# A change to a kernel

A Trainium2 kernel in Tile. Each change is traced through the code before it is run; then its result is given, and at the end why.

## The reference

~~~python
import numpy as np
def setup_inputs():
    batch, heads, seq, dim = 8, 12, 512, 64
    depth = int(np.log2(seq))
    return {
        "Q": np.random.randn(batch, heads, seq, dim).astype(np.float32),
        "K": np.random.randn(batch, heads, seq, dim).astype(np.float32),
        "V": np.random.randn(batch, heads, seq, dim).astype(np.float32),
    }
def reference(Q: np.ndarray, K: np.ndarray, V: np.ndarray) -> np.ndarray:
    batch, heads, seq, dim = Q.shape
    scale = 1.0 / np.sqrt(dim)
    mask = np.zeros((seq, seq))
    for i in range(seq):
        mask[i, i] = 1
        parent = i
        while parent > 0:
            parent = (parent - 1) // 2
            mask[i, parent] = 1
    scores = np.einsum('bhqd,bhkd->bhqk', Q, K) * scale
    scores = scores + (1 - mask) * (-1e9)
    weights = np.exp(scores - np.max(scores, axis=-1, keepdims=True))
    weights = weights / (np.sum(weights, axis=-1, keepdims=True) + 1e-10)
    return np.einsum('bhqk,bhkd->bhqd', weights, V).astype(np.float32)
import numpy as _np_drawn
_drawn = setup_inputs
def setup_inputs():
    _np_drawn.random.seed(105976188)
    return _drawn()
~~~

## The kernel

This version passes the check below.

~~~python
from contextlib import ExitStack
import numpy as np
import ml_dtypes
import concourse.bass as bass
import concourse.tile as tile
from concourse import bass_utils, mybir
from concourse._compat import with_exitstack
CODE = 2048.0
CODE_ROWS = 40
CODE_BITS = 16
NOUT = 10
BEHIND = 64
LANES = 8
COARSE = range(1, 12)
COARSE_K = range(1, 12)
BESIDE = {"K": range(3, 12), "Q": range(3, 12)}
K_BY_POOL = range(6, 12)
UNITS = (
    ("A", 0), ("B", 0), ("L", 3), ("L", 1), ("A", 3), ("B", 3),
    ("T", 0), ("T", 3), ("T", 2), ("T", 1),
    ("A", 2), ("B", 2), ("L", 0), ("L", 2), ("A", 1), ("B", 1),
)
ROWS = {"T": 0, "L": 32, "A": 64, "B": 96}
TOP = 6
TILE2 = (0, 12, 10, 2)
SELF = (2, 3, 2, 3)
ORDER = (2, 0, 3, 1)
PLACE = (1, 3, 0, 2)
def _psum_unit(u):
    return 9 * (u % 2) + u // 2
def _slot_layout(t):
    found = sorted((_psum_unit(u), ROWS[kind]) for u, (kind, s) in enumerate(UNITS) if s == t)
    return [r for _, r in found], [u for u, _ in found]
def _runs_layout(t):
    found = sorted(
        (u % 8 + 9 * (u < 8), ROWS[kind] // 32) for u, (kind, s) in enumerate(UNITS) if s == t
    )
    units, kinds = [p for p, _ in found], [k for _, k in found]
    for first in range(8):
        for x in range(-3, 4):
            for y in range(-3, 4):
                blocks = [first, first + y, first + x, first + x + y]
                if min(blocks) >= 0 and max(blocks) < 8 and [b % 4 for b in blocks] == kinds:
                    return units, (first, x, y)
    raise AssertionError(kinds)
def _nodes(u0):
    return np.concatenate(
        [4 * (ROWS[kind] + np.arange(32)) + t for kind, t in UNITS[u0:u0 + 4]]
    )
def _path(n):
    return [1.0 if c == "1" else -1.0 for c in bin(n + 1)[3:]]
def _mask_codes():
    k1 = np.zeros((64, 128), np.float32)
    q1 = np.zeros((64, 4, 128), np.float32)
    k2 = np.zeros((64, 128), np.float32)
    q2 = np.zeros((64, 4, 128), np.float32)
    for c, node in enumerate(_nodes(TOP)):
        path = _path(node)
        assert len(path) <= 7
        k1[:len(path), c] = np.array(path) * CODE
        k1[7, c] = -len(path) * CODE
    def bits(place):
        return np.array([1.0 if place >> n & 1 else -1.0 for n in range(5)])
    for c in range(128):
        block, place = divmod(c, 32)
        row = 5 * (block // 2)
        k2[row:row + 5, c] = bits(place) * CODE
        k2[10 + block, c] = CODE
    for t in range(4):
        for p in range(128):
            node = 4 * p + t
            path = _path(node)[:7]
            q1[:len(path), PLACE[t], p] = path
            q1[7, PLACE[t], p] = 1.0
            if p < 32:
                continue
            up = [node]
            while up[-1] > 0:
                up.append((up[-1] - 1) // 2)
            q2[10:14, PLACE[t], p] = -7.0
            tile_nodes = _nodes(TILE2[SELF[t] if p < 64 else t])
            found = [divmod(c, 32) for c in range(128) if tile_nodes[c] in up]
            assert len({block // 2 for block, _ in found}) == len(found)
            for block, place in found:
                row = 5 * (block // 2)
                q2[row:row + 5, PLACE[t], p] = bits(place)
                q2[10 + block, PLACE[t], p] = -5.0
    return np.concatenate([k1, q1.reshape(64, -1), k2, q2.reshape(64, -1)], axis=1)
EYE = ((0, 1, 2), (2, 3, 2), (6, -2, -1), (0, 3, 2), (1, 2, 1))
def _eye_twice():
    return np.concatenate([np.eye(128, dtype=np.float32)] * 2, axis=1)
@with_exitstack
def kernel_body(
    ctx: ExitStack,
    tc: tile.TileContext,
    Q: bass.AP,
    K: bass.AP,
    V: bass.AP,
    out: bass.AP,
):
    nc = tc.nc
    B, H, S, D = Q.shape
    P = nc.NUM_PARTITIONS
    assert S == 512 and D == 64 and P == 128 and (B * H) % 4 == 0
    scale = float(1.0 / np.sqrt(D))
    NH = B * H
    NQ = NH // 4
    NP = 2 * NQ
    KB, VB = 8, 16
    GP = KB // 2
    assert NH % VB == 0
    fp32 = mybir.dt.float32
    bf16 = mybir.dt.bfloat16
    AF = mybir.ActivationFunctionType
    ALU = mybir.AluOpType
    Qr = Q.rearrange("b h (p t) d -> p (b h) (t d)", t=4)
    Kr = K.rearrange("b h (p t) d -> p (b h) (t d)", t=4)
    Vr = V.rearrange("b h (p t) d -> p (b h) (t d)", t=4)
    Qc = Q.rearrange("b h (p s) d -> (b h p) (s d)", s=16)
    Kc = K.rearrange("b h (p s) d -> (b h p) (s d)", s=16)
    Or = out.rearrange("b h (p t) d -> p (b h) (t d)", t=4)
    perm_dram = nc.inline_tensor(_eye_twice().astype(ml_dtypes.bfloat16), name="tree_eye")
    code_dram = nc.inline_tensor(
        _mask_codes()[0:CODE_BITS].astype(ml_dtypes.bfloat16), name="tree_codes"
    )
    ctx.enter_context(tc.manual_schedule())
    consts = ctx.enter_context(tc.tile_pool(name="consts", bufs=1))
    loads = ctx.enter_context(tc.tile_pool(name="loads", bufs=3))
    beside = ctx.enter_context(tc.tile_pool(name="beside", bufs=2))
    vloads = ctx.enter_context(tc.tile_pool(name="vloads", bufs=3))
    work = ctx.enter_context(tc.tile_pool(name="work", bufs=2))
    etpool = ctx.enter_context(tc.tile_pool(name="etpool", bufs=3))
    small = ctx.enter_context(tc.tile_pool(name="small", bufs=4))
    opool = ctx.enter_context(tc.tile_pool(name="opool", bufs=NOUT))
    olast = ctx.enter_context(tc.tile_pool(name="olast", bufs=GP))
    psS = ctx.enter_context(tc.tile_pool(name="psS", bufs=1, space=bass.MemoryType.PSUM))
    psT = ctx.enter_context(tc.tile_pool(name="psT", bufs=1, space=bass.MemoryType.PSUM))
    psO = ctx.enter_context(tc.tile_pool(name="psO", bufs=1, space=bass.MemoryType.PSUM))
    ptile = consts.tile([P, 256], bf16)
    codes = consts.tile([P, 1280], bf16)
    qcoarse = consts.tile([P, 2, 4, 4, 32], bf16)
    mixed = consts.tile([P, 2, 4, 8, 4], bf16)
    first = {}
    for name, src in (("K", Kr), ("Q", Qr)):
        first[name] = olast.tile([P, 2, 4, D], fp32, name="ol")
    def first_load(eng, name, src):
        eng.dma_start(
            out=first[name][:, :, :, :].rearrange("p h t d -> p h (t d)"), in_=src[:, 0:2, :]
        )
    first_load(nc.sync, "K", Kr)
    nc.scalar.dma_start(out=ptile[:, :], in_=perm_dram.ap())
    first_load(nc.scalar, "Q", Qr)
    nc.vector.memset(codes[0:64, :], 0.0)
    nc.sync.dma_start(out=codes[0:CODE_BITS, :], in_=code_dram.ap())
    eye = ptile[:, 0:256]
    def eye_blocks(first, x, y, eye=eye):
        return bass.AP(
            eye.tensor, eye.offset + 32 * first,
            [list(eye.ap[0]), [32 * x, 2], [32 * y, 2], [1, 32]],
        )
    runs = [
        (units, eye_blocks(*blocks, mixed[:, :, :, :, :].rearrange("p n k r h -> p (n k r h)")))
        for units, blocks in map(_runs_layout, range(4))
    ]
    qperm, *perms = [eye_blocks(*e) for e in EYE]
    k1code = codes[:, 0:128]
    q1code = codes[:, 128:640]
    k2code = codes[:, 640:768]
    q2code = codes[:, 768:1280]
    idle = consts.tile([P, 512], bf16)
    nc.vector.memset(idle[:, :], 0.0)
    warm = small.tile([P, 1], fp32, name="warm")
    nc.vector.memset(warm[:, :], 0.0)
    nc.scalar.activation(out=warm[:, :], in_=warm[:, :], func=AF.Exp, scale=scale)
    nc.scalar.copy(out=codes[64:64 + CODE_ROWS, :], in_=codes[0:CODE_ROWS, :])
    NV = 2
    NE = 3
    vts, e2s = [], []
    for n in range(NE):
        e2_n = consts.tile([P, 2, 4, 128], bf16, name=f"e2_{n}")
        nc.vector.memset(e2_n[:, :, :, 0:32], 0.0)
        e2s.append(e2_n)
    for n in range(NV):
        vt_n = consts.tile([P, VB, 5, D + 2], bf16, name=f"vt{n}")
        nc.vector.memset(vt_n[:, :, :, D:D + 1], 1.0)
        vts.append(vt_n)
    def head(i, a):
        g, x = divmod(i, GP)
        return KB * g + GP * a + x if g in COARSE else 2 * i + a
    def eye_order():
        for n in range(2):
            src = eye[:, 0:128].rearrange("p (h k r) -> p k r h", h=4, k=4)
            nc.gpsimd.tensor_copy(out=mixed[:, n, :, :, :], in_=src)
    def code_order(rows):
        for n, code in enumerate((q1code, q2code)):
            src = code[rows:rows + CODE_ROWS, :].rearrange("r (t p x) -> r x t p", t=4, x=4)
            nc.gpsimd.tensor_copy(out=qcoarse[rows:rows + CODE_ROWS, n, :, :, :], in_=src)
    qsts, ksts, vsts = {}, {}, {}
    issued = {(name, h) for name in ("kst", "qst") for h in (0, 1)}
    qTs, kTs, kqps, obs, ets, ofs = {}, {}, {}, {}, {}, {}
    def load(kept, pool, name, size, src, h0, n):
        b = h0 // size
        issued.update((name, h) for h in range(h0, h0 + n))
        if b not in kept:
            kept[b] = pool.tile([P, size, 4, D], bf16, name=name)
        return nc.gpsimd.dma_start(
            out=kept[b][:, h0 % size:h0 % size + n, :, :].rearrange("p h t d -> p h (t d)"),
            in_=src[:, h0:h0 + n, :],
        )
    def load_coarse(kept, name, src, h0, n):
        assert n == KB
        issued.update((name, h) for h in range(h0, h0 + n))
        to = kept[h0 // KB] = loads.tile([P, 2, 16, D], bf16, name=name)
        return nc.gpsimd.dma_start(
            out=to[:, :, :, :].rearrange("p g s d -> p g (s d)"),
            in_=src[32 * h0:32 * (h0 + n), :].rearrange("(g r) c -> r g c", g=2),
        )
    def load_k(h0, n):
        if h0 // KB in COARSE_K:
            return load_coarse(ksts, "kst", Kc, h0, n)
        return load(ksts, loads, "kst", KB, Kr, h0, n)
    def load_q(h0, n):
        if h0 // KB in COARSE:
            return load_coarse(qsts, "qst", Qc, h0, n)
        return load(qsts, loads, "qst", KB, Qr, h0, n)
    def load_v(h0, n):
        return load(vsts, vloads, "vst", VB, Vr, h0, n)
    def spread(copy, o, part, h0, h1):
        vt, vst = vts[o % NV][:, :, :, :], vsts[o][:, :, :, :]
        assert all(("vst", VB * o + h) in issued for h in range(h0, h1))
        vt, vst = vt.bitcast(mybir.dt.uint32), vst.bitcast(mybir.dt.uint32)
        w = D // 2
        if part < 4:
            first, slot, step = ((2, 0, 3), (2, 2, -1), (1, 3, -3), (1, 1, 1))[part]
            src = vst[32:64, h0:h1, slot, :]
            src = bass.AP(
                src.tensor, src.offset, [list(src.ap[0]), list(src.ap[1]), [step * w, 2], [1, w]]
            )
            dst = vt[32 * part:32 * part + 32, h0:h1, first:first + 3:2, 0:w]
        elif part < 6:
            r = part - 4
            src = vst[64:128, h0:h1, r:3 + r:2, :]
            dst = vt[64 * r:64 * r + 64, h0:h1, 1 + r:4 + r:2, 0:w]
        else:
            j = part - 6
            src = vst[0:32, h0:h1, UNITS[TOP + j][1], :]
            dst = vt[32 * j:32 * j + 32, h0:h1, 0, 0:w]
        return copy(out=dst, in_=src)
    def spread_top(o, h0=0, h1=VB):
        for part in range(6, 10):
            spread(nc.gpsimd.tensor_copy, o, part, h0, h1)
        for part in ((), (4, 5), (4, 5), (4, 5, 2))[min(o, 3)]:
            spread(nc.gpsimd.tensor_copy, o, part, h0, h1)
    besides = {}
    def lay_beside(copy, name, g):
        kept = (ksts if name == "K" else qsts)[g]
        to = besides[name, g] = beside.tile([P, GP, 4, 2, D], bf16, name=f"{name}beside")
        dst = to[:, :, :, :, :].bitcast(mybir.dt.uint32)
        src = kept[:, :, :, :].bitcast(mybir.dt.uint32)
        if g not in COARSE:
            src = src.rearrange("p (x a) t w -> p x t a w", a=2)
        elif name == "Q" or g in COARSE_K:
            src = src.rearrange("p a s w -> p s a w")
        else:
            src = src.rearrange("p (a x) t w -> p (x t) a w", a=2)
        if g in COARSE:
            dst = dst.rearrange("p x t a w -> p (x t) a w")
        copy(out=dst, in_=src)
    def lay_q(g):
        lay_beside(nc.gpsimd.tensor_copy, "Q", g)
    def lay_early(g):
        lay_beside(nc.gpsimd.tensor_copy, "K", g)
    halves_of, every = [slice(64 * a, 64 * a + 64) for a in range(2)], slice(0, P)
    def turned(name, g, t, both, single):
        if g in BESIDE[name]:
            return [(every, both(besides[name, g]).rearrange("p a d -> p (a d)"))]
        return [(halves_of[a], single(a)) for a in range(2)]
    def transpose_one(dst, rows, units, src, perm):
        step = units[1] - units[0]
        if units[2] - units[1] == step:
            dst = dst[rows, units[0]:units[3] + 1:step, :]
        else:
            gap = units[2] - units[0]
            dst = dst[rows, units[0]:units[0] + 2 * gap, :].rearrange(
                "p (x y) c -> p x y c", x=2
            )[:, :, 0:2, :]
        nc.tensor.transpose(out=dst, in_=src, identity=perm)
    def transpose_keys(i, kqp, half):
        g, x = divmod(i, GP)
        assert all(("kst", head(i, a)) in issued for a in range(2))
        for t in range(4):
            for rows, src in turned(
                "K", g, t, lambda b: b[:, x, t, :, :], lambda a: ksts[g][:, head(i, a) % KB, t, :]
            ):
                transpose_one(kqp[:, half, :, :], rows, _slot_layout(t)[1], src, perms[t])
    def transpose_rows(i, x):
        g = i // GP
        for half in range(2):
            j = 2 * x + half
            for t, (units, perm) in enumerate(runs):
                for rows, src in turned(
                    "K", g, t, lambda b: b[:, j, t, :, :], lambda a: ksts[g][:, a, 4 * j + t, :]
                ):
                    dst = kqps[i][rows, half, units[0], :]
                    dst = bass.AP(
                        dst.tensor, dst.offset,
                        [list(dst.ap[0])] + [[32 * (u - units[0]), 2] for u in units[2:0:-1]] + [[1, 32]],
                    )
                    nc.tensor.transpose(out=dst, in_=src, identity=perm)
    def transpose_coarse(i):
        g, x = divmod(i, GP)
        kqps[i] = kqps[i - 1] if x == 3 else psT.tile([P, 2, 32, 32], bf16, name="kqp")
        if x < 2 and g in COARSE_K:
            assert all(("kst", h) in issued for h in range(KB * g, KB * g + KB))
            return transpose_rows(i, x)
        if x < 2:
            for half in range(2):
                transpose_keys(GP * g + 2 * x + half, kqps[i], half)
            return
        assert all(("qst", h) in issued for h in range(KB * g, KB * g + KB))
        for half in range(2):
            for y, t in enumerate(ORDER):
                four = 2 * x - 4 + half
                for rows, src in turned(
                    "Q", g, t, lambda b: b[:, four, t, :, :], lambda a: qsts[g][:, a, 4 * four + t, :]
                ):
                    u = 16 * half + y
                    dst = kqps[i][rows, x - 2, u:u + 13:4, :]
                    nc.tensor.transpose(out=dst, in_=src, identity=eye[:, 0:128])
    def transpose(i, halves=(0, 1)):
        g = i // GP
        if g in COARSE:
            return transpose_coarse(i)
        if 0 in halves:
            kqps[i] = psT.tile([P, 2, 32, 32], bf16, name="kqp")
            transpose_keys(i, kqps[i], 0)
        assert all(("qst", h) in issued for h in (2 * i, 2 * i + 1))
        for y, t in enumerate(ORDER if 1 in halves else ()):
            for rows, src in turned(
                "Q", g, t, lambda b: b[:, i % GP, t, :, :], lambda a: qsts[g][:, 2 * i % KB + a, t, :]
            ):
                units = [2 * y, 2 * y + 1, 2 * y + 9, 2 * y + 10]
                transpose_one(kqps[i][:, 1, :, :], rows, units, src, qperm)
    kqgs = {}
    def key_columns(i):
        whole = kqgs[i // GP][:, 0, :, :, :].rearrange("p x u c -> p (x u c)")
        return whole.rearrange("p (n j) -> p n j", j=16)
    def evac(i):
        g, x = divmod(i, GP)
        if x == 0 and g in COARSE_K:
            kqgs[g] = work.tile([P, 2, GP, 16, 32], bf16, name="kq")
        elif x == 0:
            kqgs[g] = work.tile([P, GP, 2, 16, 32], bf16, name="kq")
        if g in COARSE_K:
            dst = kqgs[g][:, 1, 2 * (x % 2):2 * (x % 2) + 2, :, :]
        elif g in COARSE:
            dst = kqgs[g][:, 2 * (x % 2):2 * (x % 2) + 2, x // 2, :, :]
        else:
            dst = kqgs[g][:, x, :, :, :]
        if g in COARSE and x >= 2:
            dst = kqgs[g][:, 1, :, :, :].rearrange("p k u c -> p (k u c)")
            src = kqps[i][:, :, :, :].rearrange("p k u c -> p (k u c)")
            return nc.vector.tensor_copy(out=dst, in_=src) if x == 3 else None
        if g in COARSE_K:
            src = kqps[i][:, :, 9, :]
            src = bass.AP(
                src.tensor, src.offset,
                [list(src.ap[0]), [-9 * 32, 2], [4, 64], [1024, 2], [1, 4]],
            )
            dst = key_columns(i)[:, :, 8 * x:8 * x + 8].rearrange("p (g n) (j h) -> p g n j h", g=2, j=2)
            return nc.vector.tensor_copy(out=dst, in_=src)
        src = kqps[i][:, :, 0:18, :]
        src = bass.AP(
            src.tensor, src.offset,
            [list(src.ap[0]), [1024, 2], [32, 8], [9 * 32, 2], [1, 32]],
        )
        nc.vector.tensor_copy(
            out=dst.rearrange("p k (x y) c -> p k x y c", y=2), in_=src
        )
    def keys(i, a, u):
        g, x = divmod(i, GP)
        if g in COARSE_K:
            whole = kqgs[g][64 * a:64 * a + 64, 0, :, :, :].rearrange("p x u c -> p (x u c)")
            return whole[:, 128 * u + x:128 * (u + 4):GP]
        return kqgs[g][64 * a:64 * a + 64, x, 0, u:u + 4, :].rearrange("p u c -> p (u c)")
    def columns(g, whole, lo, hi):
        whole = whole.rearrange("p (x c) -> p x c", x=4)
        if g in COARSE:
            return whole[:, :, lo // 4:hi // 4]
        return whole.rearrange("p x c -> p (x c)")[:, lo:hi]
    def queries(i, a, lo, hi):
        g, x = divmod(i, GP)
        rows = slice(64 * a, 64 * a + 64)
        if g in COARSE:
            every_four = kqgs[g][rows, 1, :, :, :] if g in COARSE_K else kqgs[g][rows, :, 1, :, :]
            return every_four[:, :, 4 * x:4 * x + 4, :].rearrange("p x t c -> p x (t c)")[
                :, :, lo // 4:hi // 4
            ]
        return kqgs[g][rows, x, 1, :, :].rearrange("p u c -> p (u c)")[:, lo:hi]
    def query_codes(i, a, n, lo, hi):
        g = i // GP
        rows = slice(64 * a, 64 * a + CODE_ROWS)
        if g in COARSE:
            whole = qcoarse[rows, n, :, :, :].rearrange("p x t c -> p (x t c)")
        else:
            whole = (q1code, q2code)[n][rows, :]
        return columns(g, whole, lo, hi)
    def scores1(i):
        g = i // GP
        sp = psS.tile([P, 2, 512], fp32, name="s1")
        for a in range(2):
            nc.tensor.matmul(
                out=columns(g, sp[:, a, :], 0, 512), lhsT=k1code[64 * a:64 * a + CODE_ROWS, :],
                rhs=query_codes(i, a, 0, 0, 512), start=True, stop=False,
            )
        for a in range(2):
            nc.tensor.matmul(
                out=columns(g, sp[:, a, :], 0, 512), lhsT=keys(i, a, TOP),
                rhs=queries(i, a, 0, 512), start=False, stop=True,
            )
        et = etpool.tile([P, 2, 4, 128], bf16, name="e1")
        if g in COARSE:
            dst = et[:, :, :, :].rearrange("p a t (c x) -> p a (t c) x", x=4)
            src = sp[:, :, :].rearrange("p a (x c) -> p a c x", x=4)
        else:
            dst = et[:, :, :, :].rearrange("p a t c -> p (a t c)")
            src = sp[:, :, :].rearrange("p a c -> p (a c)")
        nc.scalar.activation(out=dst, in_=src, func=AF.Exp, scale=scale)
        ets[i] = et
    def scores2(i):
        g = i // GP
        sp = psS.tile([P, 2, 4, 128], fp32, name="s2")
        flat = sp[:, :, :, :].rearrange("p a t c -> p a (t c)")
        for a in range(2):
            nc.tensor.matmul(
                out=columns(g, flat[:, a, :], 32, 512), lhsT=k2code[64 * a:64 * a + CODE_ROWS, :],
                rhs=query_codes(i, a, 1, 32, 512), start=True, stop=False,
            )
        for t, lo, hi in ((2, 32, 192), (0, 192, 256), (3, 288, 448), (1, 448, 512)):
            for a in range(2):
                nc.tensor.matmul(
                    out=columns(g, flat[:, a, :], lo, hi), lhsT=keys(i, a, TILE2[t]),
                    rhs=queries(i, a, lo, hi), start=False, stop=t == 1,
                )
        dst, src = e2s[i % NE][:, :, :, 32:128], sp[:, :, :, 32:128]
        if g in COARSE:
            src = sp[:, :, :, :].rearrange("p a x (t c) -> p a t c x", t=4)[:, :, :, 8:32, :]
            pieces = [
                (dst[:, a, :, :].rearrange("p t (c x) -> p t c x", x=4), src[:, a, :, :, :])
                for a in range(2)
            ]
        else:
            pieces = [
                (dst.rearrange("p a t c -> p (a t) c"), src.rearrange("p a t c -> p (a t) c"))
            ]
        for dst, src in pieces:
            nc.scalar.activation(out=dst, in_=src, func=AF.Exp, scale=scale)
    def values(i):
        if i < NP - 1:
            obs[i] = ob = psO.tile([P, 2, 512], fp32, name="ob")
        else:
            obs[i] = ob = psS.tile([P, 2, 512], fp32, name="s1")
        e1, e2, vt = ets[i], e2s[i % NE], vts[(2 * i // VB) % NV]
        def product(e, a, t, tile_v, lo=0, hi=128, **flags):
            nc.tensor.matmul(
                out=ob[lo:hi, a, 65 * t:65 * t + 65],
                lhsT=e[:, a, PLACE[t], lo:hi],
                rhs=vt[:, head(i, a) % VB, tile_v, 0:D + 1],
                **flags,
            )
        def halves(a):
            for t in (0, 1):
                product(e2, a, t, 1 + SELF[t], 0, 64, start=False, stop=t == 1)
                product(e2, a, t, 1 + t, 64, 128, start=False, stop=t == 1)
        for a in range(2):
            for t in range(4):
                product(e1, a, t, 0, start=t == 0, stop=False)
            for t in (2, 3):
                product(e2, a, t, 1 + t, start=False, stop=False)
            if i == NP - 1:
                halves(a)
        if i < NP - 1:
            for a in range(2):
                halves(a)
    def norm(i):
        g = i // GP
        if i >= NP - GP:
            ofs[i] = olast.tile([P, 2, 4, D], fp32, name="ol")
        elif i % GP == 0:
            ofs[g] = opool.tile([P, KB, 4, D], fp32, name="of")
        o4 = obs[i][:, :, 0:260].rearrange("p a (t c) -> p a t c", c=D + 1)
        rec = small.tile([P, 2, 4, 1], fp32, name="rec")
        first, last = head(i, 0) % KB, head(i, 1) % KB
        for a, n in ((0, 2),) if i < NP - 1 else ((0, 1), (1, 1)):
            nc.vector.reciprocal(out=rec[:, a:a + n, :, :], in_=o4[:, a:a + n, :, D:D + 1])
            if i >= NP - GP:
                dst = ofs[i][:, a:a + n, :, :]
            elif n == 2:
                dst = ofs[g][:, first:last + 1:last - first, :, :]
            nc.vector.tensor_tensor(
                out=dst,
                in0=o4[:, a:a + n, :, 0:D],
                in1=rec[:, a:a + n, :, :].to_broadcast([P, n, 4, D]),
                op=ALU.mult,
            )
    def store(eng, g):
        return eng.dma_start(
            out=Or[:, KB * g:KB * g + KB, :],
            in_=ofs[g][:, :, :, :].rearrange("p h t d -> p h (t d)"),
        )
    def store_pair(eng, i, a=0, n=2):
        h0, h1 = head(i, 0), head(i, 1)
        heads = slice(h0, h1 + 1, h1 - h0) if n == 2 else slice(head(i, a), head(i, a) + 1)
        return eng.dma_start(
            out=Or[:, heads, :],
            in_=ofs[i][:, a:a + n, :, :].rearrange("p h t d -> p h (t d)"),
        )
    def pool_program():
        K_BEFORE = {
            6: (load_k, 8 * KB, KB), 10: (spread_top, 5, 0, KB), 11: (store, nc.gpsimd, 5),
        }
        Q_BEFORE = {
            3: (load_k, 5 * KB, KB), 4: (load_k, 6 * KB, KB), 5: (spread_top, 3, 0, KB), 6: (spread_top, 3, KB, VB),
            9: (spread_top, 4, KB, VB), 10: (spread_top, 5, KB, VB),
        }
        ops = [
            (load_k, 2, 2), (load_q, 2, 2), (load_v, 0, 8), (load_k, 4, 4),
            (load_q, 4, 2), (load_q, 6, 2), (load_k, 8, 8), (load_q, 8, 8), (eye_order,),
            (load_v, 8, 8), (code_order, 0), (code_order, 64),
            (load_k, 16, 8), (load_q, 16, 8), (load_v, 16, 8),
            (load_k, 24, 8), (load_q, 24, 8), (load_v, 24, 8),
            (load_k, 32, 8), (spread_top, 0, KB, VB), (spread_top, 1, 0, KB),
            (load_v, 32, 8), (load_q, 32, 8), (load_k, 40, 8),
            (spread_top, 1, KB, VB),
        ]
        stored = 0
        for h in range(40, NH, KB):
            if h == 40:
                ops += [(load_v, h, KB), (load_q, h, KB)]
            else:
                ops += [(load_k, h, KB), (load_q, h, KB)]
            if h + KB < NH:
                ops.append((load_v, h + KB, KB))
            if h % VB == KB:
                ops.append((spread_top, h // VB, 0, KB))
            elif h >= 48:
                ops.append((spread_top, h // VB - 1, KB, VB))
            while KB * stored + KB + BEHIND <= h + KB:
                ops.append((store, nc.gpsimd, stored))
                stored += 1
        ops.append((spread_top, NH // VB - 1, KB, VB))
        ops += [(store, nc.gpsimd, q) for q in range(stored, NH // KB - 1)]
        ops += [(store_pair, nc.gpsimd, i) for i in (NP - 4, NP - 3)]
        for g in BESIDE["Q"]:
            if g in Q_BEFORE:
                ops.insert(ops.index(Q_BEFORE[g]), (lay_q, g))
                continue
            at = ops.index((load_q, KB * g, KB)) + 1
            behind = 0
            while behind < LANES:
                behind += {load_k: 1, load_q: 1, load_v: 1, store: 2, store_pair: 1}.get(ops[at][0], 0)
                at += 1
            ops.insert(at, (lay_q, g))
        for g in K_BY_POOL:
            before = K_BEFORE.get(g, (lay_q, g))
            ops.insert(ops.index(before), (lay_early, g))
        return ops
    def ready(op, i):
        f, args = op[0], op[1:]
        if f in (load_k, load_q):
            g = args[0] // KB - 3
            name = "K" if f is load_k else "Q"
            return (name, g) in besides if g in BESIDE[name] else done >= GP * (g + 1)
        if f in (code_order, eye_order):
            return True
        if f in (lay_q, lay_early):
            return done >= GP * (args[0] - 1)
        if f is load_v:
            return 2 * i >= args[0] + args[1] - 3 * VB
        if f is spread_top:
            return 2 * i >= VB * (args[0] + 1 - NV)
        if f is store_pair:
            return i > args[1]
        return i >= GP * (args[1] + 1)
    BY_VECTOR = {
        0: [(0, 0, 0, 8), (0, 7, 0, 8), (0, 2, 0, 8), (0, 6, 0, 8), (0, 9, 0, 4), (0, 3, 0, 8), (0, 8, 4, 8)],
        1: [(0, 4, 4, 8)],
        2: [(0, 1, 4, 8)],
        3: [(0, 4, 8, 16), (0, 5, 8, 16)],
        4: [(0, 3, 8, 16), (0, 0, 8, 16)],
        7: [(1, 1, 0, 8), (1, 3, 0, 8)],
        8: [(1, 0, 0, 8)],
        11: [(1, 1, 8, 16), (1, 3, 8, 16)],
        12: [(1, 0, 8, 16)],
        13: [(2, 2, 0, 8)],
        14: [(2, 3, 0, 8)],
        15: [(2, 0, 0, 8)],
        17: [(2, 2, 8, 16)],
        18: [(2, 3, 8, 16)],
        19: [(2, 0, 8, 16)],
    }
    BY_SCALAR = {
        0: [(0, 8, 0, 4), (0, 1, 0, 4), (0, 4, 0, 4), (0, 5, 0, 8)],
        2: [(0, 9, 4, 8)],
        4: [(0, 1, 8, 16), (0, 2, 8, 16)],
        8: [(1, 2, 0, 8)],
        12: [(1, 2, 8, 16)],
        15: [(2, 1, 0, 8)],
        18: [(2, 1, 8, 16)],
    }
    STEADY_VECTOR = {0: 0, 1: 1, 3: 3}
    STEADY_SCALAR = {}
    def spread_by(copy, table, steady, i):
        todo = list(table.get(i, []))
        for lead, h0 in ((4, 0), (0, 8)):
            o, j = divmod(i + lead, 8)
            if o >= 3 and o < NH // VB and j in steady:
                todo.append((o, steady[j], h0, h0 + 8))
        for args in todo:
            spread(copy, *args)
    program = pool_program()
    def pool(i):
        while program and ready(program[0], i):
            op = program.pop(0)
            op[0](*op[1:])
    def spin(name, n):
        pool, shape = (psS, [P, 2, 512]) if name == "s1" else (psO, [P, 2, 512])
        tile = pool.tile(shape, fp32, name=name)
        for _ in range(n):
            nc.tensor.matmul(
                out=tile[:, 0, :], lhsT=idle[:, 0:128], rhs=idle[:, :], start=True, stop=True
            )
    def lay_k(i):
        for g in BESIDE["K"]:
            if g not in K_BY_POOL and i == K_TURN.get(g, GP * g - 7):
                lay_beside(nc.vector.tensor_copy, "K", g)
    spin("s1", 9)
    for kept, name, src in ((ksts, "kst", "K"), (qsts, "qst", "Q")):
        kept[0] = loads.tile([P, KB, 4, D], bf16, name=name)
        nc.vector.tensor_copy(out=kept[0][:, 0:2, :, :], in_=first[src][:, :, :, :])
    TWICE = (9,)
    K_TURN = {3: 7, 4: 10, 5: 14}
    FIRST = ['XKSQ', 'SXXXKXQDVAT', 'SVATT', 'SVTT', 'STV', 'STVD']
    done = 1
    pool(-1)
    transpose(0)
    evac(0)
    valued = False
    for i in range(NP + 1):
        steps = FIRST[i] if i < len(FIRST) else "STVT" if i in TWICE else "SVT" if i == 8 else "STV"
        for n, step in enumerate(steps):
            if step == "S" and i < NP:
                scores1(i)
                scores2(i)
            if step == "V" and i >= 1:
                values(i - 1)
                norm(i - 1)
                valued = True
            if step == "T" and done < NP:
                transpose(done)
                evac(done)
                done += 1
                if "T" not in steps[n + 1:]:
                    lay_k(i)
            if step == "K":
                transpose(done, (0,))
            if step == "Q":
                transpose(done, (1,))
                evac(done)
                done += 1
            if step == "X":
                spin("s1" if valued else "ob", 2)
            if step == "D":
                spread_by(nc.vector.tensor_copy, BY_VECTOR, STEADY_VECTOR, i)
            if step == "A":
                spread_by(nc.scalar.copy, BY_SCALAR, STEADY_SCALAR, i)
        if "D" not in steps:
            spread_by(nc.vector.tensor_copy, BY_VECTOR, STEADY_VECTOR, i)
        if "A" not in steps:
            spread_by(nc.scalar.copy, BY_SCALAR, STEADY_SCALAR, i)
        if "T" not in steps:
            lay_k(i)
        pool(i)
        if i == NP - 1:
            store_pair(nc.sync, NP - 2)
    assert not program
    store_pair(nc.sync, NP - 1, 0, 1)
    store_pair(nc.scalar, NP - 1, 1, 1)
_INS = ['Q', 'K', 'V']
_OUTS = [((8, 12, 512, 64), 'float32')]
def kernel(**inputs):
    import numpy as _np
    import concourse.bacc as _bacc
    import concourse.tile as _tile
    from concourse import mybir as _mybir
    from concourse.bass_utils import run_bass_kernel_spmd as _run
    nc = _bacc.Bacc("TRN2", target_bir_lowering=False, num_devices=1)
    arrays, args = {}, []
    for name in _INS:
        a = _np.ascontiguousarray(inputs[name])
        if a.dtype.kind in "iu":
            a = a.astype(_np.int64)
        arrays[f"in_{name}_dram"] = a
        args.append(nc.dram_tensor(f"in_{name}_dram", a.shape, _mybir.dt.from_np(a.dtype), kind="ExternalInput").ap())
    for i, (shape, dtype) in enumerate(_OUTS):
        dt = _mybir.dt.from_np(_np.dtype(dtype))
        args.append(nc.dram_tensor(f"out_{i}_dram", shape, dt, kind="ExternalOutput").ap())
    with _tile.TileContext(nc) as tc:
        kernel_body(tc, *args)
    r = _run(nc, [arrays], core_ids=[0])
    got = tuple(r.results[0][f"out_{i}_dram"] for i in range(len(_OUTS)))
    return got[0]
~~~

## The check

Each version is built for the chip and then run in the instruction-level simulator with its race detector on. The run must end, and the outputs must be finite and agree with the reference within bounds. A version can fail by a data race, a semaphore race, a deadlock, NaN or inf, wrong values, a read of memory that it has not written, or a refusal by the build. The simulator fills memory that was never written with NaN and refuses most reads of bytes that still belong to an earlier tile. Tile gives a tile its slot at its first write; tiles of one tag take their slots in the order in which the code first writes them, while other ready work may be reordered; a deadlock over slots is found when the kernel is built.

## Change 1, to the kernel above

~~~diff
--- before.py
+++ after.py
@@ -630,57 +630,55 @@
             nc.tensor.matmul(
                 out=tile[:, 0, :], lhsT=idle[:, 0:128], rhs=idle[:, :], start=True, stop=True
             )
-    def lay_k(i):
-        for g in BESIDE["K"]:
-            if g not in K_BY_POOL and i == K_TURN.get(g, GP * g - 7):
-                lay_beside(nc.vector.tensor_copy, "K", g)
     spin("s1", 9)
     for kept, name, src in ((ksts, "kst", "K"), (qsts, "qst", "Q")):
         kept[0] = loads.tile([P, KB, 4, D], bf16, name=name)
         nc.vector.tensor_copy(out=kept[0][:, 0:2, :, :], in_=first[src][:, :, :, :])
-    TWICE = (9,)
-    K_TURN = {3: 7, 4: 10, 5: 14}
-    FIRST = ['XKSQ', 'SXXXKXQDVAT', 'SVATT', 'SVTT', 'STV', 'STVD']
-    done = 1
+    EARLY = "X K S Q S X6 K X Q D0 V A0 T D1 A1 S V A2 T T D2 S V T T D3 A3 S T V D4 A4 S T V D5"
+    TURNS = {7: 'S T L3 V', 8: 'S V T', 9: 'S T V T', 10: 'S T L4 V', 14: 'S T L5 V'}
+    done, scored, valued = 1, 0, 0
     pool(-1)
     transpose(0)
     evac(0)
-    valued = False
-    for i in range(NP + 1):
-        steps = FIRST[i] if i < len(FIRST) else "STVT" if i in TWICE else "SVT" if i == 8 else "STV"
-        for n, step in enumerate(steps):
-            if step == "S" and i < NP:
-                scores1(i)
-                scores2(i)
-            if step == "V" and i >= 1:
-                values(i - 1)
-                norm(i - 1)
-                valued = True
-            if step == "T" and done < NP:
-                transpose(done)
-                evac(done)
-                done += 1
-                if "T" not in steps[n + 1:]:
-                    lay_k(i)
-            if step == "K":
-                transpose(done, (0,))
-            if step == "Q":
-                transpose(done, (1,))
-                evac(done)
-                done += 1
-            if step == "X":
-                spin("s1" if valued else "ob", 2)
-            if step == "D":
-                spread_by(nc.vector.tensor_copy, BY_VECTOR, STEADY_VECTOR, i)
-            if step == "A":
-                spread_by(nc.scalar.copy, BY_SCALAR, STEADY_SCALAR, i)
-        if "D" not in steps:
-            spread_by(nc.vector.tensor_copy, BY_VECTOR, STEADY_VECTOR, i)
-        if "A" not in steps:
-            spread_by(nc.scalar.copy, BY_SCALAR, STEADY_SCALAR, i)
-        if "T" not in steps:
-            lay_k(i)
-        pool(i)
+    def step(token):
+        nonlocal done, scored, valued
+        kind, n = token[0], token[1:]
+        if kind == "S" and scored < NP:
+            scores1(scored)
+            scores2(scored)
+            scored += 1
+        if kind == "V" and valued < NP:
+            values(valued)
+            norm(valued)
+            valued += 1
+        if kind in "TK" and done < NP:
+            transpose(done, (0, 1) if kind == "T" else (0,))
+        if kind == "Q":
+            transpose(done, (1,))
+        if kind in "TQ" and done < NP:
+            evac(done)
+            done += 1
+        if kind == "X":
+            spin("s1" if valued else "ob", int(n or 2))
+        if kind == "D":
+            for args in BY_VECTOR.get(int(n), []):
+                spread(nc.vector.tensor_copy, *args)
+        if kind == "A":
+            for args in BY_SCALAR.get(int(n), []):
+                spread(nc.scalar.copy, *args)
+        if kind == "L":
+            lay_beside(nc.vector.tensor_copy, "K", int(n))
+    for token in EARLY.split():
+        step(token)
+        if token[0] in "STVQ":
+            pool(valued)
+    for i in range(scored, NP + 1):
+        turn = "S T V" if i not in TURNS else TURNS[i]
+        for token in turn.split():
+            step(token)
+        spread_by(nc.vector.tensor_copy, BY_VECTOR, STEADY_VECTOR, i)
+        spread_by(nc.scalar.copy, BY_SCALAR, STEADY_SCALAR, i)
+        pool(valued)
         if i == NP - 1:
             store_pair(nc.sync, NP - 2)
     assert not program
~~~

### Trace

1. The diff, in order.
   - `lay_k` is removed. Its VectorE copies into the `Kbeside` tag now come from tokens `L3`, `L4`, `L5`.
   - `FIRST`, `TWICE` and `K_TURN` become `EARLY` and `TURNS`. The counters become `done`, `scored`, `valued`.
   - `step(token)` dispatches S (tags `s1`, `s2`, `e1`, `e2_n`), V (`ob`, `of`/`ol`, `rec`), T/K/Q (`kqp`, `kq`), X (spin into `s1` or `ob`), and D/A (copies into `vt0`).
   - The early loop calls `pool(valued)` after each S, T, V, Q. The main loop runs from `scored` to NP, then `spread_by` and `pool(valued)`.

2. Counters by hand.
   - `EARLY` has six S tokens (pairs 0 to 5) and five V tokens (pairs 0 to 4).
   - `done` starts at 1. Two Q make 3, then T makes 4, TT 6, TT 8, T 9, T 10.
   - The old strings gave 2, 4, 6, 8, 9, 10 after i=0..5, with six score pairs and five value pairs. The totals agree.
   - The main loop starts at i=6 with `scored`=6, `valued`=5, so S handles pair i and V pair i-1. At i=48, S is skipped by `scored < NP` and V takes pair 47. This closes.

3. Do the L tokens keep the beside tiles right?
   - `BESIDE["K"]` is groups 3 to 11, and 6 to 11 belong to `K_BY_POOL`.
   - The remaining 3, 4, 5 were laid at i=7, 10, 14 after the T. The new turns say `'S T L3 V'`, `'S T L4 V'`, `'S T L5 V'`.
   - Group 3 is first transposed with `done`=12. `done` is 10 after `EARLY`, 11 after i=6, and 12 after the T of i=7, so L3 precedes the first transpose of pair 12 at i=8. This closes for L3.
   - Later turns: i=8 makes 13, i=9 makes 15, i=10 makes 16, and L4 follows at once, before transpose 16 at i=11. Transpose 20 needs i=15, and L5 is at i=14. All three close.

4. Does the pool run a store too early?
   - `ready` wants `i >= GP * (args[1] + 1)` for a store. The argument is now `valued`; for group 0 it must reach 4, and `norm(0..3)` has then been emitted.
   - For `store_pair`, `i > args[1]` with `valued`=45 means pair 44 is normalised.
   - In the early loop `pool(valued)` runs more often, but `valued` never exceeds the pairs already normalised, and the queue order of `program` does not change. This closes.

5. Spins. `X6` makes one `ob` tile with six matmuls where three `X` made three tiles of two. `int(n or 2)` gives 6. Each matmul has `start=True, stop=True` and reads `idle`, which was memset to 0.0. `values(0)` takes the next `ob` tile, and its first product uses `start=t == 0`. The spin result is not read, so this closes.

6. Who writes `vt0` before each V?
   - `vts` gets only `nc.vector.memset(vt_n[:, :, :, D:D + 1], 1.0)`, which is column 64. Columns 0 to 63 come from `spread` alone.
   - `values(0)` uses `head(0,0)=0` and `head(0,1)=1`. It reads `vt[:, head, 0, 0:65]` on all 128 partitions through `product(e1, a, t, 0, ...)`, then slots 3 and 4 (t = 2, 3) and the others in `halves`.
   - The tokens up to the first V are `X K S Q S X6 K X Q D0 V`. `A0` comes next.
   - D0 holds parts 0, 7, 2, 6 for heads 0..7, part 9 for heads 0..3, part 3 for heads 0..7, and part 8 for heads 4..7.
   - A0 holds `(0, 8, 0, 4), (0, 1, 0, 4), (0, 4, 0, 4), (0, 5, 0, 8)`.

7. Which bytes does A0 alone own for heads 0 and 1?
   - Part 8 gives j=2: `vt[64:96, 0:4, 0, 0:64]`.
   - Part 1 gives partitions 32:64, slots 2 and 4.
   - Part 4 gives partitions 0:64, slots 1 and 3. Part 5 gives partitions 64:128, slots 2 and 4.
   - Could GpSimd have filled them? The earliest entry for o=0 is `(spread_top, 0, KB, VB)`, which covers heads 8 to 15 only.
   - D1 is `(0, 4, 4, 8)` and D2 is `(0, 1, 4, 8)`, both heads 4 to 7, and both come later than the first V.
   - No other line writes these bytes before the first V.

8. Was this order present before?
   - In the old loop at i=0, `'XKSQ'` has neither D nor A, so both tables for 0 ran at the end of i=0, ahead of V at i=1. The A after V in `'SXXXKXQDVAT'` called `BY_SCALAR` with i=1, which has no entry.
   - In the new string, `A0` stands after that V, so the four copies moved behind their consumer.

9. Could a dependency repair the order?
   - Accesses are ordered by the sequence in which they are traced. The matmuls of `values(0)` are traced before the ScalarE copies of A0, so the copies become writes that follow reads, and must wait for those matmuls. No edge runs from A0 to `values(0)`.
   - This is therefore no race: the read is ordered first on every schedule.

10. What does the read give?
    - `vt0` is a `consts` tile with `bufs=1`, and nothing earlier held its slot. Columns 0 to 63 of partitions 64:96, slot 0, heads 0 and 1 are never-written bytes, which are NaN in the simulator.
    - The Trainium skill page on TensorE states that a matmul computes `lhsT.T @ rhs`, summing over the partitions. A NaN in 32 rows of the contraction reaches every output row, even where the weight is 0.
    - `ob[:, a, 65*t:65*t+64]` is NaN for heads 0 and 1. `norm(0)` multiplies it into `of`, and `store` of group 0 carries it to DRAM.

11. Remaining places, briefly.
    - `values(1)` reads heads 2 and 3 after A0, so it is served.
    - `values(2)` reads heads 4 and 5 after D1, A2 and D2.
    - `values(4)` reads heads 8 and 9 after D3, A3, D4, A4, with heads 8..15 of parts 6 to 9 from `spread_top`. These close.

12. Weighing. The counters, beside tiles, stores and spins close. The one fault is certain on every schedule: `V` in `D0 V A0` consumes rows of `vt0` that A0 has yet to write. The bytes belong to no earlier tile, so the refusal for another tile's bytes does not apply. NaN enters the first `values` matmuls and the outputs of heads 0 and 1. The forecast is NaN, with an outright report of an unwritten read as the near alternative.

Verdict before the run: it produces NaN or inf (chance of passing: 3 in 100).

### Result

The version read memory that it had not written, or went out of bounds.

~~~text
RuntimeError: Attempt to read data for sbuf tensor vt0_116 (id: 17) accessed memory that's partially uninitialized
~~~

## Trying a fix

Steps 6 to 10 found this fault: the message's `vt0_116` is the `vt0` tile that `values(0)` reads. The message's partly uninitialized read fits `V` before `A0` in `EARLY`. The repair must trace A0 before the first V; moving that token suffices.

~~~diff
--- before.py
+++ after.py
@@ -635,5 +635,5 @@
         kept[0] = loads.tile([P, KB, 4, D], bf16, name=name)
         nc.vector.tensor_copy(out=kept[0][:, 0:2, :, :], in_=first[src][:, :, :, :])
-    EARLY = "X K S Q S X6 K X Q D0 V A0 T D1 A1 S V A2 T T D2 S V T T D3 A3 S T V D4 A4 S T V D5"
+    EARLY = "X K S Q S X6 K X Q D0 A0 V T D1 A1 S V A2 T T D2 S V T T D3 A3 S T V D4 A4 S T V D5"
     TURNS = {7: 'S T L3 V', 8: 'S V T', 9: 'S T V T', 10: 'S T L4 V', 14: 'S T L5 V'}
     done, scored, valued = 1, 0, 0
~~~

D0 and A0 together fill every slot of heads 0 to 3 before `values(0)`. D1, A2 and D2 finish heads 4 to 7 before `values(2)`, and `spread_top` at `done` 8 with D3, D4 and A4 serves `values(4)`. The remaining risk is a second fault in the more frequent `pool(valued)` calls, such as a slot wait; `load_v` of head 48 stays behind `load_k` of head 40, which needs `done` 12, so that looks small. Chance of passing: 93 in 100.

The patched version passed the check.

The pass confirms that tracing A0 before the first `V` removes the unwritten read, and that the early `pool(valued)` calls bring no slot deadlock in this build; the patched version was not run on a chip. The patch cures the fault. It keeps the counters, tokens and turns of the change, and gives up only the place of A0 behind `V`. Any place of A0 between the load and the first `V` would also fill the operand, for instance after the first `Q`.

## Why change 1 failed

The deciding rule, from the code and the message: an operand of a matmul must be written by lines traced before its read. Tile orders the accesses that it is given; it does not move a later write ahead of a read.

By the code's order a chip would multiply leftover SBUF bytes into heads 0 and 1 (not run).

The trace in hindsight. The trace found the right fault, but its first choice of outcome was off: it expected NaN in the outputs, and the run stopped at the read itself. Step 12 ranked the unwritten read as "the near alternative". Steps 6 to 9 decided the case.

Step 11, "`values(4)` reads heads 8 and 9": pair 4 is in group 1, which is in `COARSE`, so `head(4, a)` is 8 + 4a, heads 8 and 12. Its close holds, since the copies cover heads 8 to 15.

Step 5, "`values(0)` takes the next `ob` tile": a plain `X` after `K` takes an `ob` tile between `X6` and `V`. The conclusion holds, since no spin result is read.

The patched version keeps the counters, `TURNS` and `X6`, so its pass settles those doubts for the simulator.

To carry over. When a schedule is rewritten as explicit tokens, list for each consumer token the table entries that fill its operand, including those the old loop ran implicitly at the end of a turn, and check that each is traced before it.
